# A change to a kernel

A Trainium2 kernel in raw Bass. Each change is traced through the code before it is run; then its result is given, and at the end why.

## The inputs

From the reference program:

~~~python
D_MODEL = 1024
BATCH = 1
SEQ = 512
DEPTH = 2
DEC_BATCH = 8
DEC_SEQ = 1
PAST_LEN = 256
PAGE_SIZE = 128
N_MIXERS = 2
N_HEADS = 16
HEAD_DIM = 64
N_KV = 4
GROUP = N_HEADS // N_KV
Q_DIM = N_HEADS * HEAD_DIM
KV_DIM = N_KV * HEAD_DIM
ROT_DIM = HEAD_DIM // 4
ROPE_THETA = 500000.0
D_FF = 2816
BLOCK = 64
N_SEL = 8
WINDOW = 512
CMP_HIDDEN = 128
FORCE = 1.0e4
N_IDX = 8
IDX_DIM = 64
DSA_TOPK = 256
Q_BLOCK = 128
NSA_COLS = Q_DIM + 6 * KV_DIM + 3 * N_HEADS
DSA_COLS = Q_DIM + 2 * KV_DIM + N_IDX * IDX_DIM + IDX_DIM + N_IDX
RMS_EPS = 1e-6
NEG = -1e30
kernel_name = 'nsa_dsa_macaron_hybrid_step'
_drawn_inputs = setup_inputs
def setup_inputs(seed: int = 0) -> dict:
    key = jax.random.key(seed)
    ks = jax.random.split(key, 20)
    n_a = len(range(0, DEPTH, N_MIXERS))
    n_b = len(range(1, DEPTH, N_MIXERS))
    n_pages = PAST_LEN // PAGE_SIZE
    n_used = DEC_BATCH * n_pages
    n_pool = n_used + n_used // 4
    win_buf = min(WINDOW, PAST_LEN)
    f32 = jnp.float32
    nrm = lambda k, shape, sc: jax.random.normal(k, shape, f32) * sc
    page_table = jax.random.permutation(ks[7], n_pool)[:n_used].reshape(DEC_BATCH, n_pages).astype(jnp.int32)
    return {
        'x_prompt': nrm(ks[0], (BATCH, SEQ, D_MODEL), 1.0),
        'x_sample': nrm(ks[1], (DEC_BATCH, DEC_SEQ, D_MODEL), 1.0),
        'cache_nsa_cmp': nrm(ks[2], (n_a, n_pool, PAGE_SIZE, 2, N_KV, HEAD_DIM), 1.0),
        'cache_nsa_slc': nrm(ks[3], (n_a, n_pool, PAGE_SIZE, 2, N_KV, HEAD_DIM), 1.0),
        'state_nsa_win': nrm(ks[4], (n_a, DEC_BATCH, win_buf, 2, N_KV, HEAD_DIM), 1.0),
        'cache_dsa_kv': nrm(ks[5], (n_b, n_pool, PAGE_SIZE, 2, N_KV, HEAD_DIM), 1.0),
        'cache_dsa_idx': nrm(ks[6], (n_b, n_pool, PAGE_SIZE, IDX_DIM), 1.0),
        'page_table': page_table,
        'norm_g': 1.0 + nrm(ks[8], (DEPTH, 3, D_MODEL), 0.01),
        'w_ffn_in': nrm(ks[9], (DEPTH, 2, D_MODEL, 2 * D_FF), D_MODEL ** -0.5),
        'w_ffn_out': nrm(ks[10], (DEPTH, 2, D_FF, D_MODEL), D_FF ** -0.5),
        'w_nsa_in': nrm(ks[11], (n_a, D_MODEL, NSA_COLS), D_MODEL ** -0.5),
        'w_nsa_out': nrm(ks[12], (n_a, Q_DIM, D_MODEL), Q_DIM ** -0.5),
        'nsa_cmp_pos': nrm(ks[13], (n_a, BLOCK, 2, HEAD_DIM), 0.1),
        'nsa_cmp_w1': nrm(ks[14], (n_a, 2, BLOCK, HEAD_DIM, CMP_HIDDEN), (BLOCK * HEAD_DIM) ** -0.5),
        'nsa_cmp_w2': nrm(ks[15], (n_a, 2, CMP_HIDDEN, HEAD_DIM), CMP_HIDDEN ** -0.5),
        'w_dsa_in': nrm(ks[16], (n_b, D_MODEL, DSA_COLS), D_MODEL ** -0.5),
        'w_dsa_out': nrm(ks[17], (n_b, Q_DIM, D_MODEL), Q_DIM ** -0.5),
        'final_norm_g': 1.0 + nrm(ks[18], (D_MODEL,), 0.01),
    }
def setup_inputs(seed=0):
    import zlib
    import numpy as np
    out = dict(_drawn_inputs(seed))
    spreads = {}
    factors = {}
    for name, (base, spread) in spreads.items():
        noise = np.random.default_rng([zlib.crc32(name.encode()), seed]).standard_normal(out[name].shape)
        drawn = base * np.exp(spread * noise) if base else spread * noise
        out[name] = jnp.asarray(drawn.astype(out[name].dtype))
    for name, factor in factors.items():
        out[name] = (out[name] * factor).astype(out[name].dtype)
    return out
~~~

## The kernel

This version passes the check below. Parts that the changes do not touch are left out, as marked.

~~~python
from contextlib import ExitStack
import concourse.bass as bass
from concourse import mybir
F32 = mybir.dt.float32
FR = mybir.dt.float32r
BF16 = mybir.dt.bfloat16
I32 = mybir.dt.int32
ACT = mybir.ActivationFunctionType
ALU = mybir.AluOpType
AX = mybir.AxisListType
ds = bass.ds
P = 128
D = 1024
KC = D // P
TP = 512
TS = 8
T = TP + TS
# ... lines 18 to 21 left out
HEADS = 16
HD = 64
KV = 4
# ... lines 25 to 28 left out
SCALE = HD ** -0.5
# ... lines 30 to 33 left out
    def __init__(self):
        self.regions = []
        self.total = 0
    def add(self, name, count, src, cols, per=2):
# ... lines 38 to 43 left out
        self.nc, self.sig, self.stream, self.const, self.c_const = nc, sig, Stream(), const, consts
# ... lines 45 to 57 left out
        self.ident, self.causal_f, self.ones, self.cos = views["ident"], views["causal_f"], views["ones"], views["cos"]
        self.sin, self.cadd, self.c01, self.hsel = views["sin"], views["cadd"], views["c01"], views["hsel"]
        self.esel, self.hmask, self.bmask, self.rep = views["esel"], views["hmask"], views["bmask"], views["rep"]
# ... lines 61 to 67 left out
        self.a_lo_done, self.start_loaded, self.turned = sem("a_lo_done"), sem("start_loaded"), sem("turned")
# ... lines 69 to 76 left out
        self.h_hi = self.h_ctx.enter_context(self.nc.sbuf_tensor(f"h_hi_{self.h_n}", [P, KC, LOW + TS], FR, side="right"))
        self.h_lo = self.h_ctx.enter_context(self.nc.sbuf_tensor(f"h_lo_{self.h_n}", [P, KC, T], FR, side="right"))
# ... lines 79 to 83 left out
    for name, at, count, src, cols, per in e.stream.regions:
# ... lines 85 to 97 left out
        turns = (hi - at - k) // per
# ... lines 99 to 122 left out
def warm_up(e, pe, out, count):
    for _ in range(count):
        pe.matmul(out, e.ident_b[:, :], e.causal_b[:, :], start=True, stop=True)
# ... lines 126 to 160 left out
    def __init__(self, e, sb, y_ps, up_ps):
        self.e, self.y_ps, self.up_ps = e, y_ps, up_ps
        self.rows, self.gain_rows = sb("x_rows", [P, NT, D]), sb("gain_rows", [7 * KC, P])
        self.squares, self.sumsq, self.spread = sb("start_squares", [P, D]), sb("start_sumsq", [P, NT]), sb("rs_diag", [P, T])
# ... lines 165 to 272 left out
    def __init__(self, e, sb, gate_ps, up_ps, y_ps, x_base):
        self.e, self.x_base = e, x_base
        self.y, self.rows, self.last_sq = sb("y", [P, KC, T]), sb("y_rows", [P, NT, D]), sb("last_sq", [P, NT * P])
        self.tiles = (gate_ps, up_ps, y_ps[0], y_ps[1], gate_ps)
        self.stat = y_ps[1][:, 1, 0:NT]
        self.n, self.sums, self.scratch = e.norm_n + 1, sums_of(e) + KC - 1, sb("root_of_eps", [P, 1])
# ... lines 279 to 289 left out
        def turn(t, first, last):
            rows = P if t < 4 else TS
            for k in range(first, last):
                pe.wait_ge(e.y_done, k + 1)
                m = pe.transpose(self.tiles[t][0:rows, k // 4, k % 4 * P:(k % 4 + 1) * P], self.y[:, k, t * P:t * P + rows],
                                 e.ident[:, :])
                if k % 4 == 3:
                    m.then_inc(e.row_turned, 1)
# ... lines 298 to 353 left out
    layer, which = n // 2, n % 2
# ... lines 355 to 357 left out
        def src_in(pair, side, at, half=half):
            return w_in[:, :, ds(at(pair * P + (side * DFF + half * FH * P)), P)]
        def src_out(pair, side, at, half=half):
# ... lines 361 to 363 left out
def ffn(e, n, norm, x_base):
# ... lines 365 to 369 left out
    with ExitStack() as ctx:
# ... lines 371 to 384 left out
        block = ctx.enter_context(nc.Block())
        @block.sync
        def _(sp):
            if begin:
                begin.sync(sp)
            load_units(e, sp, in0[0] + 2, min(end + 2, e.stream.total))
            if finish:
                finish.sync(sp)
        @block.gpsimd
        def _(pool):
            if begin:
                begin.gpsimd(pool)
            square_last(e, pool)
            square_sum_pool(e, pool, x_base + KC)
# ... lines 399 to 524 left out
        def _(dve):
            def strip_of(b, q, f, j):
# ... lines 527 to 533 left out
                dst, hi = (a_lo[:, j, :], a_hi[:, j, :]) if isinstance(j, int) else (a_lo[:, ds(j, 1), :], a_hi[:, ds(j, 1), :])
# ... lines 535 to 540 left out
            def x_of(half, u, side, q, i):
# ... lines 542 to 547 left out
                dve.scalar_tensor_tensor(xi, y_ps[side][:, :, 0:TH], 0.5, xi, ALU.mult, ALU.add).then_inc(e.x_done, 1)
# ... lines 549 to 612 left out
class Signal:
    def __init__(self, sem):
        self.sem, self.base = sem, 0
    def wait(self, eng, n):
        eng.wait_ge(self.sem, n + self.base)
class Chain:
    def __init__(self, eng, mark):
        self.eng, self.mark, self.n = eng, mark, 0
# ... lines 621 to 624 left out
def projection_regions(e, name, w, cols, groups):
    view = w.rearrange("(k p) n -> p k n", p=P)
    def src(group, side, at):
# ... lines 628 to 633 left out
def projection(e, name, norm, z, groups, cols, cached):
# ... lines 635 to 638 left out
    with ExitStack() as ctx:
        z_low = ctx.enter_context(nc.sbuf_tensor(f"{name}_z_low", [TS, 512], F32))
        banks = [ctx.enter_context(nc.psum_tensor(f"{name}_z_ps{t}", [P, 512], F32)) for t in range(NT)]
# ... lines 642 to 647 left out
        block = ctx.enter_context(nc.Block())
        @block.sync
        def _(sp):
            cached.load_small(sp)
            for u in range(u0 + 2, u1 + 3):
                load_units(e, sp, u, u + 1)
                for n in cached.turns_of(u - u0):
                    if n < 18:
                        cached.load_page(sp, n - 2)
                if u == u1:
                    for i in range(2):
                        cached.load_w1(sp, i)
        @block.gpsimd
        def _(pool):
            square_last(e, pool)
            pool.memset(e.h_hi[:, :, T:LOW].bitcast(F32), 0.0).then_inc(pads.sem, 1)
            pool.memset(z[:, NT - 1, :], 0.0).then_inc(pads.sem, 1)
            for g in range(groups):
                z_act.wait(pool, g * 3 + 3)
                row = z[0:TS, NT - 1, g * 512:(g + 1) * 512]
                pool.tensor_tensor(row, row, z_low[:, :], ALU.add).then_inc(low_added.sem, 1)
# ... lines 669 to 738 left out
        def in_of(g, t, first=0):
# ... lines 740 to 744 left out
        def _(act):
            def evacuate(g, t):
# ... lines 747 to 757 left out
                act.activation(out_of(g, t), in_of(g, t), ACT.Copy, scale=e.rs_col[:, t:t + 1]).then_inc(z_act.sem, 1)
            build_h_act(e, act, norm)
            def spread(u):
                for n in cached.turns_of(u):
                    if n % 2 == 1:
                        cached.spread(act, n, lambda dst, src: act.activation(dst, src, ACT.Copy))
# ... lines 764 to 787 left out
        def _(dve):
# ... lines 789 to 795 left out
            def spread(u):
                for n in cached.turns_of(u):
                    if n % 2 == 0:
                        cached.spread(dve, n, dve.tensor_copy)
# ... lines 800 to 841 left out
def split_hi4(e, act, base, g, side):
# ... lines 843 to 845 left out
    act.activation(e.w_hi[slot][:, 0:1024], e.w_stage[slot][:, 0:1024], ACT.Copy).then_inc(e.hi_done, 1)
# ... lines 847 to 858 left out
def rope_products(chain, eng, *args):
    v, c4, s4, tc, ts_ = rope_parts(*args)
    chain(eng.tensor_tensor(tc, v[:, :, :, 0:16], c4, ALU.mult))
    chain(eng.tensor_tensor(ts_, v[:, :, :, 0:16], s4, ALU.mult))
def rope_sums(chain, eng, *args):
    v, _, _, tc, ts_ = rope_parts(*args)
    chain(eng.tensor_tensor(v[:, :, :, 0:8], tc[:, :, :, 0:8], ts_[:, :, :, 8:16], ALU.subtract))
    chain(eng.tensor_tensor(v[:, :, :, 8:16], tc[:, :, :, 8:16], ts_[:, :, :, 0:8], ALU.add))
# ... lines 867 to 912 stand in the diff
    return m
def copy_job(job, prompt_ps, sample_ps, copy):
    _, dst, scale = job
    copy(dst[:, 0:TP], prompt_ps[:, :], scale)
    return copy(dst[:, TP:T], sample_ps[:, 0:TS], scale)
# ... lines 918 to 924 stand in the diff
    M = 4 * S
    PT = 2560
    with ExitStack() as ctx:
        def sb(n, shape, dt=F32):
            return ctx.enter_context(nc.sbuf_tensor(f"{name}_{n}", shape, dt))
        def ps(n, shape):
            return ctx.enter_context(nc.psum_tensor(f"{name}_{n}", shape, F32))
        probs = [[sb(f"p{i}{par}", [P, (i + 1) * P]) for par in range(2)] for i in range(4)]
        probs_t = [sb(f"pt{k}", [P, PT]) for k in range(2)]
        neg_max, sums, weight = sb("neg_max", [P, 4, 2]), sb("sums", [P, 4, 2]), sb("weight", [P, 4, 2])
        masked = any(b.bias is None for b in branches)
        diagonal = sb("diagonal", [P, TP]) if masked else None
        s_ps = [ps(f"s_ps{k}", [P, 2, 512]) for k in range(2)]
        t_ps = [ps(f"t_ps{k}", [P, 512]) for k in range(2)]
        o_ps = [ps(f"o_ps{k}", [P, 512]) for k in range(2)]
        s_ready, max_done, p_ready, weight_done, scaled, t_ready, act_copied, dve_copied, pv_done, o_act, o_dve = e.sig(
# ... lines 941 to 946 stand in the diff
        def turns_through(m, par):
            return 6 * (m // 4) + (1, 2, 3 + par, 5 + par)[m % 4]
        def block_at(i, kc, par):
            return kc * P if par == 0 else (i - kc) * P
# ... lines 951 to 958 left out
        def _(sp):
            prefetch(sp)
        def mask_of(b, i):
            if branches[b].bias is None:
                return diagonal[:, TP - (i + 1) * P:TP]
            return branches[b].bias[:, i, 0:(i + 1) * P]
        @block.gpsimd
        def _(pool):
# ... lines 967 to 976 stand in the diff
                    gate = branches[b].gate
                    by = 1.0 if gate is None else gate[0][:, i, 3 * head + gate[1]:3 * head + gate[1] + 1]
                    pool.tensor_scalar(probs[i][par][:, :], probs[i][par][:, :], weight[:, i, par:par + 1], by,
                                       ALU.mult, ALU.mult).then_inc(scaled.sem, 1)
        @block.tensor
        def _(pe):
            def scores(m):
                i, b, p = m % 4, m // 4 % nb, m // (4 * nb)
                width, bank = (i + 1) * P, s_ps[m % 2]
# ... lines 986 to 992 left out
            def turn(m):
                s, i = m // 4, m % 4
                for g, pars in groups_of(i):
                    if 6 * s + g >= 2:
                        if g == 3:
                            act_copied.wait(pe, s + 1)
                        else:
                            dve_copied.wait(pe, 5 * s + (-1, 0, 1, 0, 2, 3)[g])
                    scaled.wait(pe, 2 * m + pars[-1] + 1)
                    for par in pars:
                        at = par * (i + 1) * P if len(pars) == 2 else 0
                        for kc in range(i + 1):
                            to = at + block_at(i, kc, par)
                            mm = pe.transpose(t_ps[g % 2][:, to:to + P], probs[i][par][:, kc * P:(kc + 1) * P], e.ident[:, :])
                    mm.then_inc(t_ready.sem, 1)
            def o_free(s):
                p = s // nb
                if p >= 2:
                    o_act.wait(pe, p - 1)
                    o_dve.wait(pe, p - 1)
            def compressed_values(s):
# ... lines 1014 to 1019 stand in the diff
            def values(s, kc):
                p, b = s // nb, s % nb
                if kc == 0:
                    act_copied.wait(pe, s + 1)
                    dve_copied.wait(pe, 5 * s + 5)
                    if b == 0 and compressed is None:
                        o_free(s)
                for par in range(2):
                    mm = pe.matmul(o_ps[p % 2][par * HD:(par + 1) * HD, kc * P:512],
                                   branches[b].v_of(kc, 2 * (p // 4) + par), moving(s, kc, par),
# ... lines 1030 to 1042 stand in the diff
                    if i == 1 and (s - 1) % nb == 0 and compressed is not None:
                        compressed_values(s - 1)
                    if i == 2:
                        values(s - 1, 0)
                    if i == 3:
# ... lines 1048 to 1056 left out
        def _(act):
            def exp(m):
                i = m % 4
                for par in range(2):
                    max_done.wait(act, 2 * m + par + 1)
                    act.activation(probs[i][par][:, :], probs[i][par][:, :], ACT.Exp, bias=neg_max[:, i, par:par + 1],
                                   scale=-1.0, accum_out=sums[:, i, par:par + 1]).then_inc(p_ready.sem, 1)
            def copy(s):
# ... lines 1065 to 1067 left out
                for par in range(2):
                    ins = act.activation(pt_of(s, 1, par), t_ps[1][:, par * 256:(par + 1) * 256].rearrange("p (k n) -> p k n", n=P),
                                         ACT.Copy)
                ins.then_inc(act_copied.sem, 1)
            def output(p):
                pv_done.wait(act, nb * p + nb)
# ... lines 1074 to 1085 stand in the diff
                    output((s - 1) // nb - 1)
            for p in range((S - 2) // nb, 8):
                output(p)
        @block.vector
        def _(dve):
            def maximum(m):
                i, b = m % 4, m // 4 % nb
# ... lines 1093 to 1104 left out
            def copy(m):
# ... lines 1106 to 1108 left out
                for g, pars in groups_of(i):
                    t_ready.wait(dve, 6 * s + g + 1)
                    if i == 0:
                        dst = bass.AP(probs_t[s % 2], 0, [[PT, P], [2048, 2], [1, P]])
                    else:
                        dst = pt_of(s, i, pars[0])
                    k = len(pars) * (i + 1)
                    dve.tensor_copy(dst, t_ps[g % 2][:, 0:k * P].rearrange("p (k n) -> p k n", n=P)).then_inc(dve_copied.sem, 1)
            def output(p):
                pv_done.wait(dve, nb * p + nb)
# ... lines 1119 to 1124 stand in the diff
                s, i = m // 4, m % 4
                if m < M:
# ... lines 1127 to 1132 stand in the diff
                    copy(m - 1)
                if i == 1 and s >= 2 and (s - 1) % nb == 0:
                    output((s - 1) // nb - 1)
            for p in range((S - 2) // nb, 8):
                output(p)
# ... lines 1138 to 1140 left out
def out_projection(e, name, norm, ot, x_base):
# ... lines 1142 to 1146 left out
    with ExitStack() as ctx:
        ot_hi = ctx.enter_context(nc.sbuf_tensor(f"{name}_ot_hi", [P, KC, T], FR))
        ot_lo = ctx.enter_context(nc.sbuf_tensor(f"{name}_ot_lo", [P, KC, T], FR))
        y_ps = [ctx.enter_context(nc.psum_tensor(f"{name}_y_ps{i}", [P, 2, 512], F32)) for i in range(2)]
        hi_done, lo_done = e.sig("o_hi_done", "o_lo_done")
        block = ctx.enter_context(nc.Block())
        @block.sync
        def _(sp):
            load_units(e, sp, u0 + 2, min(u0 + KC + 2, e.stream.total))
        @block.gpsimd
        def _(pool):
            square_sum_pool(e, pool, x_base)
# ... lines 1159 to 1180 left out
        def _(act):
            for k in range(KC):
                act.activation(ot_hi[:, k, :], ot[:, k, :], ACT.Copy).then_inc(hi_done.sem, 1)
            split_hi(e, act, u0 + 1, 0, KC * P)
            for q in range(1, KC // 2):
                for side in range(2):
                    split_hi(e, act, u0 + side, q, KC * P)
                if ahead:
                    for k in (2 * q - 2, 2 * q - 1):
                        act.wait_ge(e.x_done, x_base + k + 1)
                        h_hi_of(e, act, norm, k)
            split_hi(e, act, u0 + KC, 0, e.cols_of(u0 + KC))
            if ahead:
                act.wait_ge(e.x_done, x_base + KC - 1)
                h_hi_of(e, act, norm, KC - 2)
        @block.vector
        def _(dve):
            for k in range(KC):
                hi_done.wait(dve, k + 1)
                dve.tensor_tensor(ot_lo[:, k, :], ot[:, k, :], ot_hi[:, k, :].bitcast(F32), ALU.subtract).then_inc(lo_done.sem, 1)
# ... lines 1201 to 1225 left out
NB, PB = 41, 8
PAIRS = 32
W1_PAIRS = 8
W1_UNITS = 2 * PAIRS // W1_PAIRS
class Cached:
    def __init__(self, e, kt, w2, pos_rows, pages):
        self.e, self.kt, self.w2, self.pos_rows = e, kt, w2, pos_rows
        self.pages = [pages[:, i, :] for i in range(4)]
        self.w1 = [pages[:, 2 * i:2 * i + 2, :].rearrange("p a n -> p (a n)") for i in range(2)]
        self.w1_in, (self.w1_used,) = e.sig(*[f"cmp_w1_landed{i}" for i in range(4)]), e.sig("cmp_w1_used")
        self.pos_in, self.turned, self.even_done, self.odd_done = e.sig("cmp_pos_landed", "cmp_turned", "cmp_even_done", "cmp_odd_done")
        self.page_in = e.sig(*[f"cmp_page_landed{i}" for i in range(4)])
        self.banks = None
# ... lines 1239 to 1245 left out
    def load_page(self, sp, i):
        e = self.e
        page = sp.value_load(e.table[0:1, i:i + 1], min_val=0, max_val=e.cache_nsa_cmp.shape[1] - 1)
        if i >= 4:
            self.turned.wait(sp, 2 + i - 3)
        sp.dma_start(self.pages[i % 4][:, :], e.cache_nsa_cmp[0, ds(page, 1)].rearrange("o p c k d -> (o p) (c k d)"))\
          .then_inc(self.page_in[i % 4].sem, 16)
    def load_w1(self, sp, u):
        e = self.e
        c, lg = u // (W1_UNITS // 2), u % (W1_UNITS // 2)
        if u < 2:
            self.turned.wait(sp, 2 + 14 + 2 * u)
# ... lines 1258 to 1264 left out
    def bank(self, n):
        return self.banks[n % len(self.banks)]
    def turn(self, pe, n, z=None):
        e, bank = self.e, self.bank(n)
        if n >= len(self.banks):
            self.emptied(pe, n - len(self.banks))
        if n < 2:
            self.pos_in.wait(pe, 48)
            m = pe.transpose(bank[:, 0:64], self.pos_rows[:, n, :, :].rearrange("p a d -> p (a d)"), e.ident[0:64, 0:64])
        elif n < 18:
            i = n - 2
            self.page_in[i % 4].wait(pe, 16 * (i // 4 + 1))
            for j in range(4):
                m = pe.transpose(bank[:, j * P:(j + 1) * P], self.pages[i % 4][:, j * P:(j + 1) * P], e.ident[:, :])
        else:
            col = 1024 + (n - 18) * P
            for t in range(4):
                m = pe.transpose(bank[:, t * P:(t + 1) * P], z[:, t, col:col + P], e.ident[:, :])
        m.then_inc(self.turned.sem, 1)
    def spread(self, eng, n, copy):
        self.turned.wait(eng, n + 1)
        done, bank, kt = (self.odd_done if n % 2 else self.even_done), self.bank(n), self.kt
        for par in range(2):
            for a in range(2):
                rows, to = slice(par * HD, (par + 1) * HD), slice(a * HD, (a + 1) * HD)
                if n < 2:
                    if par != a:
                        continue
                    dst = kt[rows, :, n, :, NB - 1].rearrange("p l k -> p k l")
                    src = bank[rows, a:64:2].unsqueeze(1).to_broadcast([HD, KV, PAIRS])
                elif n < 18:
                    b = PB + 2 * (n - 2)
                    dst = kt[to, :, :, :, b:b + 2].rearrange("p l c k n -> p (c k) n l")[:, par::2, :, :]
                    src = bank[rows, :].rearrange("p (j n l a) -> p j n l a", j=4, n=2, a=2)[:, :, :, :, a]
                else:
                    c, chunk = (n - 18) // 2, (n - 18) % 2
                    dst = kt[to, :, c, 2 * chunk + par, 0:PB].rearrange("p l n -> p n l")
                    src = bank[rows, :].rearrange("p (n l a) -> p n l a", n=PB, a=2)[:, :, :, a]
                ins = copy(dst, src)
        ins.then_inc(done.sem, 1)
def compress(e, z, cached, kc_t, vc_prompt, vc_sample, gates, g_bh, qt_raw, qs_raw, probs, k_cols, stores):
    nc = e.nc
    UNITS = W1_UNITS
    with ExitStack() as ctx:
        def sb(n, shape, dt=F32):
            return ctx.enter_context(nc.sbuf_tensor(f"cmp_{n}", shape, dt))
        def psb(n, shape=(P, 512)):
            return ctx.enter_context(nc.psum_tensor(f"cmp_{n}", list(shape), F32))
# ... lines 1313 to 1320 left out
        t_ps = [psb(f"t_ps{i}") for i in range(4)]
        pre_ps = [psb(f"pre_ps{c}") for c in range(2)]
        k_ps, v_ps = psb("k_ps"), psb("v_ps")
        st_ps, s_ps = t_ps[0:2], t_ps[2]
# ... lines 1325 to 1333 left out
        block = ctx.enter_context(nc.Block())
        @block.sync
        def _(sp):
            for u in range(2, UNITS):
                cached.load_w1(sp, u)
            out = e.nsa_cmp_p[0, 0].rearrange("(t p) c k d -> p t (c k d)", p=P)
            sp.dma_start(out, z[:, 0:4, 1024:1536]).then_inc(e.stored, 16)
            sp.dma_start(e.nsa_cmp_s[0].rearrange("b s c k d -> (b s) (c k d)"), z[0:TS, 4, 1024:1536]).then_inc(e.stored, 16)
            k_rot.wait(sp, 8)
            for dst, src in stores:
                sp.dma_start(dst, src).then_inc(e.stored, 16)
            sp.dma_start(e.nsa_win_s[0, :, 0:255], e.state_nsa_win[0, :, 1:256]).then_inc(e.stored, 16)
            e.stores += 3 + len(stores)
        @block.gpsimd
        def _(pool):
            pool.memset(kc_z[:, :, :], 0.0).then_inc(zeroed.sem, 1)
            chain = Chain(pool, k_rot)
            for col in k_cols:
                rope(chain, pool, z[:, :, col:col + KV * HD], KV, e.cos, e.sin, rope_k[0], rope_k[1])
            raw_act.wait(pool, 4)
            raw_dve.wait(pool, 4)
            spread_queries(Chain(pool, raw_spread), pool, qs_raw, qt_raw)
        @block.scalar
        def _(act):
# ... lines 1358 to 1365 left out
            for j in range(1, 8, 2):
# ... lines 1367 to 1369 left out
                copy_job(raw_jobs[j], t_ps[2], t_ps[3], copy).then_inc(raw_act.sem, 1)
# ... lines 1371 to 1373 left out
            act.activation(probs[:, :, :, :], probs[:, :, :, :], ACT.Exp).then_inc(e_done.sem, 1)
            gelu(1)
        @block.tensor
        def _(pe):
            def raw_job(j):
# ... lines 1379 to 1381 left out
                turn_job(e, pe, raw_jobs[j][0], t_ps[b], t_ps[b + 1]).then_inc(raw_turned.sem, 1)
# ... lines 1383 to 1388 left out
            def keys():
# ... lines 1390 to 1441 left out
        def _(dve):
# ... lines 1443 to 1448 left out
            for j in range(0, 8, 2):
# ... lines 1450 to 1452 left out
                copy_job(raw_jobs[j], t_ps[0], t_ps[1],
                         lambda o, x, s: dve.tensor_scalar(o, x, s, None, ALU.mult)).then_inc(raw_dve.sem, 1)
# ... lines 1455 to 1499 left out
def spread_queries(chain, pool, qs, q):
    chain(pool.memset(qs[:, :], 0.0))
    for c in range(2):
        for par in range(2):
            rows, at = slice(par * HD, (par + 1) * HD), 8 * c + 4 * par
            dst = qs[rows, c * 256:(c + 1) * 256].rearrange("p (b n) -> p b n", b=TS)[:, :, at:at + 4]
# ... lines 1506 to 1511 left out
def sample_loads(e, sp, rows, rows_of, landed, first, last, table=None):
    if first == 0:
        sp.wait_ge(e.stored, 16 * e.stores)
    for i in range(first, last):
# ... lines 1516 to 1520 left out
        src = rows_of(i, page)
        if len(rows[i].shape) == 3:
            src = src.rearrange("p (a s) -> p a s", a=2)
        sp.dma_start(rows[i], src).then_inc(landed[i % 4].sem, 16)
class SampleBranch:
    def __init__(self, rows, landed, kt_new, v_new, gate=None, bias=None):
        self.rows, self.landed, self.kt_new, self.v_new, self.gate, self.bias = rows, landed, kt_new, v_new, gate, bias
def samples(e, name, qs, branches, compressed, o_sample, prefetch=None):
    nc = e.nc
    nb = len(branches)
    R = TS * nb
    KEYS = 257
    with ExitStack() as ctx:
        def sb(n, shape, dt=F32):
            return ctx.enter_context(nc.sbuf_tensor(f"{name}_{n}", shape, dt))
        def psb(n):
            return ctx.enter_context(nc.psum_tensor(f"{name}_{n}", [P, 512], F32))
        kt = [sb(f"kt{g}", [P, 4, 2, KEYS]) for g in range(2)]
        prob, p_new = [sb(f"prob{g}", [P, KEYS]) for g in range(2)], sb("p_new", [P, 2, TS])
        p_t, p_nt = sb("p_t", [P, 512]), sb("p_nt", [TS, 2 * P])
# ... lines 1541 to 1543 left out
        k_ps, s_ps, o_ps = ([psb(f"{n}{i}") for i in range(2)] for n in ("k_ps", "s_ps", "o_ps"))
        t_ps, x_ps = psb("t_ps"), psb("x_ps")
        turned, k_dve, k_act, new_keys, s_ready, step, exp_done, p_ready = e.sig(
            "sample_k_turned", "sample_k_copied_dve", "sample_k_copied_act", "sample_new_keys", "sample_scores",
            "sample_step", "sample_exp_done", "sample_probs")
        p_turned, p_dve, p_act, pv_done, o_dve, o_act, o_turned = e.sig(
# ... lines 1550 to 1552 left out
        block = ctx.enter_context(nc.Block())
# ... lines 1554 to 1564 left out
            def _(sp):
                prefetch(sp)
        @block.gpsimd
        def _(pool):
            for n in range(2 * nb):
                k, g = n // 2, n % 2
                if k > 0:
                    s_ready.wait(pool, n - 1)
                pool.tensor_copy(kt[g][:, :, :, KEYS - 1], branches[k].kt_new[:, :, 4 * g:4 * g + 4].rearrange("p c j -> p j c"))\
                    .then_inc(new_keys.sem, 1)
        @block.tensor
        def _(pe):
            def turn_keys(n):
# ... lines 1578 to 1580 left out
                for half in range(2):
                    i = 2 * b + half
                    branches[k].landed[i % 4].wait(pe, 16 * (i // 4 + 1))
# ... lines 1584 to 1586 left out
                m.then_inc(turned.sem, 1)
# ... lines 1588 to 1604 left out
            def turn_probs(k):
# ... lines 1606 to 1616 left out
                m.then_inc(p_turned.sem, 1)
# ... lines 1618 to 1671 left out
        def copy_keys(eng, n, copy, mark):
            k, b = n // TS, n % TS
            turned.wait(eng, n + 1)
# ... lines 1675 to 1685 left out
        def _(act):
            def copy(dst, src):
                return act.activation(dst, src, ACT.Copy)
            def exp(k, g):
                step.wait(act, steps_to_max(k, g))
                if k > 0:
                    p_turned.wait(act, k)
                act.activation(prob[g][:, :], s_ps[g][:, 0:KEYS], ACT.Exp, bias=neg_max[:, g:g + 1], accum_out=r[:, g:g + 1])\
                   .then_inc(exp_done.sem, 1)
            def copy_probs(k):
                p_turned.wait(act, k + 1)
                if k > 0:
                    pv_done.wait(act, k)
                copy(p_t[:, 256:512], x_ps[:, 256:512]).then_inc(p_act.sem, 1)
# ... lines 1700 to 1716 left out
            pv_done.wait(act, nb)
            copy(o_rows[:, 1, :], o_ps[1][:, 0:256]).then_inc(o_act.sem, 1)
            place(act, copy, 1)
        @block.vector
        def _(dve):
# ... lines 1722 to 1730 left out
            def scale(k):
# ... lines 1732 to 1740 left out
            def copy_probs(k):
                p_turned.wait(dve, k + 1)
                if k > 0:
                    pv_done.wait(dve, k)
                copy(p_t[:, 0:256], t_ps[:, 0:256]).then_inc(p_dve.sem, 1)
# ... lines 1746 to 1774 left out
            pv_done.wait(dve, nb)
            copy(o_rows[:, 0, :], o_ps[0][:, 0:256]).then_inc(o_dve.sem, 1)
# ... lines 1777 to 1787 left out
def nsa(e):
    nc = e.nc
    with ExitStack() as mix:
        def sb(n, shape, dt=F32, ctx=mix):
            return ctx.enter_context(nc.sbuf_tensor(f"nsa_{n}", shape, dt))
        z = sb("z", [P, NT, NSA_COLS])
        gates, kc_t = sb("gates", [P, NT, 3 * HEADS]), sb("kc_t", [P, 2, 40])
        vc_prompt, vc_sample = sb("vc_prompt", [8, 256]), sb("vc_sample", [32, 256])
        g_bh = sb("g_bh", [P, 2, 3])
        k_cols, qs_raw = (1536, 2048), e.sq[:, 0:512]
        stores = []
        for i, (out_p, out_s) in enumerate(((e.nsa_slc_p, e.nsa_slc_s), (e.nsa_win_p, None))):
            v = out_p[0, 0].rearrange("(t p) c k d -> p t (c k d)", p=P)
            stores.append((v, z[:, 0:4, k_cols[i]:k_cols[i] + 512]))
            if out_s is not None:
# ... lines 1803 to 1814 stand in the diff
        qs = sb("qs", [P, 512], ctx=inner)
        early = sb("win_rows", [P, 5, 512], ctx=inner)
        kts = [sb(f"kt{i}", [P, 2, T], ctx=inner) for i in range(2)]
# ... lines 1818 to 1830 stand in the diff
        v_at = lambda i: lambda kc, kv: z[:, kc, k_cols[i] + 256 + kv * HD:k_cols[i] + 256 + (kv + 1) * HD]
        win_rows = [early[:, i, :] for i in range(5)]
        win_rows += [z[:, t, 1536:2560].rearrange("p (a s) -> p a s", a=2)[:, :, 0:256] for t in range(NT)]
        def slc_row(i, page):
            return e.cache_nsa_slc[0, ds(page, 1)].rearrange("o p c k d -> (o p) (c k d)")
# ... lines 1836 to 1845 stand in the diff
            win_rows += [late[:, i, :] for i in range(6)]
            samples(e, "snsa", qs, [SampleBranch(rows, landed[0], kts[0][:, :, TP:T], z[0:TS, 4, 1792:2048], g_bh[:, :, 1]),
                                    SampleBranch(win_rows, landed[1], kts[1][:, :, TP:T], z[0:TS, 4, 2304:2560], g_bh[:, :, 2])],
                    (qs_raw, kc_t, vc_sample, g_bh[:, :, 0]), ot[:, :, TP:T],
                    lambda sp: sample_loads(e, sp, win_rows, win_row, landed[1], 10, 16))
        inner.close()
        out_projection(e, "nsa", 2, ot, e.x_rows)
# ... lines 1853 to 1859 left out
def dsa_front(e, z, qt, kt, bias, s_s):
    nc = e.nc
    u0, first = e.stream.start("dsa.rest"), e.stream.start("dsa.qi")
# ... lines 1863 to 1872 left out
    with ExitStack() as ctx:
        def sb(n, shape, dt=F32):
            return ctx.enter_context(nc.sbuf_tensor(f"dsa_{n}", shape, dt))
# ... lines 1876 to 1883 left out
        banks = [ctx.enter_context(nc.psum_tensor(f"dsa_z_ps{t}", [P, 512], F32)) for t in range(NT)]
# ... lines 1885 to 1897 left out
        block = ctx.enter_context(nc.Block())
# ... lines 1899 to 1907 left out
        def _(sp):
            load_units(e, sp, u0 + 2, first + 4)
            for i in range(16):
                page = sp.value_load(e.table[0:1, i:i + 1], min_val=0, max_val=e.cache_dsa_idx.shape[1] - 1)
                sp.dma_start(pages[:, i, :], e.cache_dsa_idx[0, ds(page, 1)].rearrange("o p d -> (o p) d")).then_inc(pages_in.sem, 16)
            load_units(e, sp, first + 4, first + UNITS + 2)
            ki_rot.wait(sp, 4)
            sp.dma_start(e.dsa_idx_p[0, 0].rearrange("(t p) d -> p t d", p=P), z[:, 0:4, 2048:2112]).then_inc(e.stored, 16)
            sp.dma_start(e.dsa_idx_s[0].rearrange("b s d -> (b s) d"), z[0:TS, 4, 2048:2112]).then_inc(e.stored, 16)
            k_rot.wait(sp, 8)
            k_rot_dve.wait(sp, 4)
            z_act.wait(sp, evacuated(NT - 1, 3) + 4)
            kv = e.dsa_kv_p[0, 0].rearrange("(t p) c k d -> p t (c k d)", p=P)
            for t in range(4):
                sp.dma_start(kv[:, t, :], z[:, t, 1024:1536]).then_inc(e.stored, 16)
            sp.dma_start(e.dsa_kv_s[0].rearrange("b s c k d -> (b s) (c k d)"), z[0:TS, 4, 1024:1536]).then_inc(e.stored, 16)
            e.stores += 7
        @block.gpsimd
        def _(pool):
# ... lines 1927 to 1951 left out
            pool.tensor_scalar(wi[:, :, :], z[:, :, 2112:2120], IDX_SCALE, None, ALU.mult).then_inc(wi_done.sem, 1)
# ... lines 1953 to 1998 left out
        def _(pe):
# ... lines 2000 to 2041 left out
            def x_free(job):
                (x_act if by_act(job - 1) else x_dve).wait(pe, jobs_of(by_act(job - 1), job - 1))
# ... lines 2044 to 2050 left out
            def turn(job, col, n):
                x_free(job)
                for t in range(4):
                    m = pe.transpose(x0[0:n, t * P:(t + 1) * P], z[:, t, col:col + n], e.ident[:, :])
                m.then_inc(x_turned.sem, 1)
# ... lines 2056 to 2376 left out
        bias_s, qt, kt, bias = sb("bias_s", [TS, 257]), sb("qt", [P, 8, T]), sb("kt", [P, 2, T]), sb("bias", [P, 4, TP], BF16)
# ... lines 2378 to 2393 left out
        ot, inner = sb("ot", [P, 8, T]), mix.enter_context(ExitStack())
# ... lines 2395 to 2424 left out
    rep = np.zeros((P, P), np.float32)
    rep[n, i] = 1
# ... lines 2427 to 2456 left out
        def sig(*names):
            for name in names:
                if name not in signals:
                    signals[name] = Signal(ctx.enter_context(nc.semaphore(name)))
            return [signals[name] for name in names]
# ... lines 2462 to 2482 left out
        e.sq, e.sumsq = sb("sq", [P, T]), sb("sumsq", [P, NT * P])
# ... lines 2484 to 2515 left out
~~~

## The check

Each version is built for the chip and then run in the instruction-level simulator with its race detector on. The run must end, and the outputs must be finite and agree with the reference within bounds. A version can fail by a data race, a semaphore race, a deadlock, NaN or inf, wrong values, a read of memory that it has not written, or a refusal by the build. The simulator fills memory that was never written with NaN and refuses most reads of bytes that still belong to an earlier tile.

## Change 1, to the kernel above

~~~diff
--- before.py
+++ after.py
@@ -867,46 +867,72 @@
 def rope(chain, eng, *args):
     rope_products(chain, eng, *args)
     rope_sums(chain, eng, *args)
-def turn_stage(e, name, jobs, probs, p_t, vc_prompt, v_bd):
-    nc = e.nc
-    with ExitStack() as ctx:
-        ps = [ctx.enter_context(nc.psum_tensor(f"{name}_turn_ps{i}", [P, 512], F32)) for i in range(6)]
-        t_ps, v_ps = (ctx.enter_context(nc.psum_tensor(f"{name}_{n}", [P, 512], F32)) for n in ("ca_t_ps", "ca_v_ps"))
-        turned, read_act, read_dve, p_turned, v_ready = e.sig("qk_turned", "turn_read_act", "turn_read_dve", "ca_turned",
-                                                              "ca_values_spread")
-        block = ctx.enter_context(nc.Block())
-        @block.tensor
-        def _(pe):
-            for i in range(4):
-                m = pe.transpose(t_ps[:, i * P:(i + 1) * P], probs[:, i, :, :].rearrange("p h n -> p (h n)"), e.ident[:, :])
-            m.then_inc(p_turned.sem, 1)
-            pe.matmul(v_ps[:, 0:256], e.rep[0:8, :], vc_prompt[0:8, :], start=True, stop=True).then_inc(v_ready.sem, 1)
-            for i, (src, _, _) in enumerate(jobs):
-                if i >= 3:
-                    (read_act if (i - 3) % 2 else read_dve).wait(pe, (i - 3) // 2 + 1)
-                b = 2 * (i % 3)
-                turn_job(e, pe, src, ps[b], ps[b + 1]).then_inc(turned.sem, 1)
-        @block.scalar
-        def _(act):
-            p_turned.wait(act, 1)
-            act.activation(p_t, t_ps[:, :], ACT.Copy)
-            for i in range(1, len(jobs), 2):
-                turned.wait(act, i + 1)
-                copy_job(jobs[i], ps[2 * (i % 3)], ps[2 * (i % 3) + 1],
-                         lambda o, x, s: act.activation(o, x, ACT.Copy, scale=s)).then_inc(read_act.sem, 1)
-        @block.vector
-        def _(dve):
-            for i in range(0, len(jobs), 2):
-                turned.wait(dve, i + 1)
-                copy_job(jobs[i], ps[2 * (i % 3)], ps[2 * (i % 3) + 1],
-                         lambda o, x, s: dve.tensor_scalar(o, x, s, None, ALU.mult)).then_inc(read_dve.sem, 1)
-            v_ready.wait(dve, 1)
-            for kv in range(KV):
-                dve.tensor_tensor(v_bd[:, 4 * kv:4 * kv + 4, :],
-                                  v_ps[:, kv * HD:(kv + 1) * HD].unsqueeze(1).to_broadcast([P, 4, HD]),
-                                  e.hsel[:, 4 * kv:4 * kv + 4].unsqueeze(2).to_broadcast([P, 4, HD]), ALU.mult)
-    for s, n in ((turned, len(jobs)), (read_act, len(jobs) // 2), (read_dve, (len(jobs) + 1) // 2)):
-        s.base += n
+class Opening:
+    JOBS, FIRST = 9, 3
+    def __init__(self, e, z, k_cols, kts, qt, probs, p_t, vc_prompt, v_bd):
+        self.e, self.z, self.kts, self.qt, self.probs, self.p_t = e, z, kts, qt, probs, p_t
+        self.vc_prompt, self.v_bd = vc_prompt, v_bd
+        self.keys = [[(k_cols[b] + c * P, kts[b][:, c, 0:TP]) for b in range(2)] for c in range(2)]
+        q = [(j * P, qt[:, j, 0:TP]) for j in range(8)]
+        self.first = self.keys[0] + q[0:1]
+        self.later = q[1:4] + self.keys[1] + q[4:8]
+        self.turned, self.read_act, self.read_dve, self.aux_turned, self.spread_done = e.sig(
+            "qk_turned", "turn_read_act", "turn_read_dve", "ca_turned", "ca_values_spread")
+    def bind(self, s_ps, o_ps):
+        self.first_ps = [s_ps[0][:, 0, :], s_ps[0][:, 1, :], s_ps[1][:, 0, :]]
+        self.p_ps, self.job_ps = o_ps
+    def turn(self, pe, col, bank):
+        for t in range(4):
+            m = pe.transpose(bank[:, t * P:(t + 1) * P], self.z[:, t, col:col + P], self.e.ident[:, :])
+        m.then_inc(self.turned.sem, 1)
+    def first_turns(self, pe):
+        for (col, _), bank in zip(self.first, self.first_ps):
+            self.turn(pe, col, bank)
+        self.read_act.wait(pe, 2)
+        self.read_dve.wait(pe, 1)
+    def aux_turns(self, pe):
+        e, z = self.e, self.z
+        for i in range(4):
+            m = pe.transpose(self.p_ps[:, i * P:(i + 1) * P], self.probs[:, i, :, :].rearrange("p h n -> p (h n)"), e.ident[:, :])
+        m.then_inc(self.aux_turned.sem, 1)
+        pe.matmul(self.job_ps[:, 0:256], e.rep[0:8, :], self.vc_prompt[0:8, :], start=True, stop=True)
+        for i, col in enumerate([self.keys[c][b][0] for b in range(2) for c in range(2)] + [j * P for j in range(8)]):
+            m = pe.transpose(self.job_ps[:, 256 + TS * i:256 + TS * (i + 1)], z[0:TS, 4, col:col + P], e.ident[0:TS, 0:TS])
+        m.then_inc(self.aux_turned.sem, 1)
+    def job(self, pe, n):
+        if n == 0:
+            self.spread_done.wait(pe, 1)
+        else:
+            self.read_act.wait(pe, 3 + n)
+        self.turn(pe, self.later[n][0], self.job_ps)
+    def scale_of(self, col):
+        return SCALE if col < HEADS * HD else 1.0
+    def first_copies_act(self, act):
+        for i in (0, 2):
+            self.turned.wait(act, i + 1)
+            col, dst = self.first[i]
+            act.activation(dst, self.first_ps[i], ACT.Copy, scale=self.scale_of(col)).then_inc(self.read_act.sem, 1)
+    def probs_copy(self, act):
+        self.aux_turned.wait(act, 1)
+        act.activation(self.p_t, self.p_ps[:, :], ACT.Copy).then_inc(self.read_act.sem, 1)
+    def job_copy(self, act, n):
+        self.turned.wait(act, self.FIRST + n + 1)
+        col, dst = self.later[n]
+        act.activation(dst, self.job_ps[:, :], ACT.Copy, scale=self.scale_of(col)).then_inc(self.read_act.sem, 1)
+    def first_copy_dve(self, dve):
+        self.turned.wait(dve, 2)
+        dve.tensor_copy(self.first[1][1], self.first_ps[1]).then_inc(self.read_dve.sem, 1)
+    def spread(self, dve):
+        e = self.e
+        self.aux_turned.wait(dve, 2)
+        for kv in range(KV):
+            dve.tensor_tensor(self.v_bd[:, 4 * kv:4 * kv + 4, :],
+                              self.job_ps[:, kv * HD:(kv + 1) * HD].unsqueeze(1).to_broadcast([P, 4, HD]),
+                              e.hsel[:, 4 * kv:4 * kv + 4].unsqueeze(2).to_broadcast([P, 4, HD]), ALU.mult)
+        for b in range(2):
+            dve.tensor_copy(self.kts[b][:, :, TP:T], self.job_ps[:, 256 + 2 * TS * b:256 + 2 * TS * (b + 1)].rearrange("p (c n) -> p c n", c=2))
+        dve.tensor_scalar(self.qt[:, :, TP:T], self.job_ps[:, 256 + 4 * TS:256 + 12 * TS].rearrange("p (j n) -> p j n", j=8),
+                          SCALE, None, ALU.mult).then_inc(self.spread_done.sem, 1)
 def turn_job(e, pe, src, prompt_ps, sample_ps):
     for t in range(NT):
         m = pe.transpose(prompt_ps[:, t * P:(t + 1) * P] if t < NT - 1 else sample_ps[:, 0:P], src(t), e.ident[:, :])
@@ -918,7 +944,7 @@
 class Branch:
     def __init__(self, kt, v_of, bias=None, gate=None):
         self.kt, self.v_of, self.bias, self.gate = kt, v_of, bias, gate
-def attention(e, name, qt, branches, compressed, ot, prefetch, aside=None, prepare=None):
+def attention(e, name, qt, branches, compressed, ot, prefetch, aside=None, prepare=None, opening=None):
     nc = e.nc
     nb = len(branches)
     S = 8 * nb
@@ -941,6 +967,9 @@
             "scores_ready", "max_done", "probs_ready", "weight_done", "probs_scaled", "probs_turned", "act_copied",
             "dve_copied", "pv_done", "o_read_act", "o_read_dve")
         masks_set, = e.sig("masks_set")
+        JOB_AT = 3
+        if opening is not None:
+            opening.bind(s_ps, o_ps)
         block = ctx.enter_context(nc.Block())
         def groups_of(i):
             return ((0, (0, 1)),) if i == 0 else ((1, (0, 1)),) if i == 1 else ((2 * i - 2, (0,)), (2 * i - 1, (1,)))
@@ -967,10 +996,10 @@
             if masked:
                 pool.memset(diagonal[:, 0:TP - P], 0.0).then_inc(masks_set.sem, 1)
                 pool.tensor_copy(diagonal[:, TP - P:TP], e.causal_f[:, :]).then_inc(masks_set.sem, 1)
-            if prepare is not None:
-                prepare(pool)
             for m in range(M):
                 i, b, p = m % 4, m // 4 % nb, m // (4 * nb)
+                if m == 8 and prepare is not None:
+                    prepare(pool)
                 for par in range(2):
                     weight_done.wait(pool, 2 * m + par + 1)
                     head = 8 * (p // 4) + 4 * par + p % 4
@@ -1014,6 +1043,11 @@
                 p = s // nb
                 p_t, v_bd = compressed
                 o_free(s)
+                if p == 0:
+                    opening.read_act.wait(pe, 3)
+                    opening.spread_done.wait(pe, 1)
+                if p == 1:
+                    opening.read_act.wait(pe, 3 + opening.JOBS)
                 for par in range(2):
                     head = 8 * (p // 4) + 4 * par + p % 4
                     pe.matmul(o_ps[p % 2][par * HD:(par + 1) * HD, :], v_bd[:, head, :], p_t, start=True, stop=False)
@@ -1030,13 +1064,22 @@
                                    start=kc == 0 and b == 0 and compressed is None, stop=b == nb - 1 and kc == 2)
                 if kc == 2:
                     mm.then_inc(pv_done.sem, 1)
-            warm_up(e, pe, o_ps[0][:, 0:P], 64)
+            if opening is None:
+                warm_up(e, pe, o_ps[0][:, 0:P], 64)
+            else:
+                opening.first_turns(pe)
             scores(0)
             scores(1)
+            if opening is not None:
+                opening.aux_turns(pe)
             for m in range(M + 1):
                 s, i = m // 4, m % 4
                 if m + 2 < M:
+                    if opening is not None and m + 2 == 4 * nb:
+                        opening.read_act.wait(pe, 3 + 1)
                     scores(m + 2)
+                if opening is not None and 0 <= m - JOB_AT < opening.JOBS:
+                    opening.job(pe, m - JOB_AT)
                 if m >= 1:
                     turn(m - 1)
                 if m >= 5:
@@ -1074,12 +1117,18 @@
                 g = p % 4
                 act.activation(ot[g % 2 * HD:(g % 2 + 1) * HD, 4 * (p // 4) + g // 2, 0:TP], o_ps[p % 2][0:HD, :], ACT.Copy)\
                    .then_inc(o_act.sem, 1)
+            if opening is not None:
+                opening.first_copies_act(act)
             exp(0)
             exp(1)
+            if opening is not None:
+                opening.probs_copy(act)
             for m in range(M + 1):
                 s, i = m // 4, m % 4
                 if m + 2 < M:
                     exp(m + 2)
+                if opening is not None and 0 <= m - JOB_AT < opening.JOBS:
+                    opening.job_copy(act, m - JOB_AT)
                 if i == 2:
                     copy(s)
                 if i == 1 and s >= 2 and (s - 1) % nb == 0:
@@ -1119,6 +1168,8 @@
                 g = p % 4
                 dve.tensor_copy(ot[g % 2 * HD:(g % 2 + 1) * HD, 4 * (p // 4) + 2 + g // 2, 0:TP], o_ps[p % 2][HD:P, :])\
                    .then_inc(o_dve.sem, 1)
+            if opening is not None:
+                opening.first_copy_dve(dve)
             maximum(0)
             maximum(1)
             for m in range(M + 1):
@@ -1127,6 +1178,8 @@
                     weigh(m)
                 if m + 2 < M:
                     maximum(m + 2)
+                if m == 1 and opening is not None:
+                    opening.spread(dve)
                 if aside is not None:
                     aside(dve, m)
                 if m >= 1 and i != 2:
@@ -1803,12 +1856,11 @@
                 stores.append((out_s[0].rearrange("b s c k d -> (b s) (c k d)"), z[0:TS, 4, k_cols[i]:k_cols[i] + 512]))
             else:
                 stores.append((e.nsa_win_s[0, :, 255].rearrange("b c k d -> b (c k d)"), z[0:TS, 4, k_cols[i]:k_cols[i] + 512]))
-        turns = mix.enter_context(ExitStack())
         with ExitStack() as ctx:
             kt, w2 = sb("cmp_kt", [P, PAIRS, 2, KV, NB], ctx=ctx), sb("cmp_w2_rows", [P, 2, HD], ctx=ctx)
             cached = Cached(e, kt, w2, sb("cmp_pos_rows", [64, 2, 2, HD], ctx=ctx), sb("cmp_pages", [P, 4, 512], ctx=ctx))
             projection(e, "nsa", 1, z, 5, NSA_COLS, cached)
-            probs = turns.enter_context(nc.sbuf_tensor("nsa_ca_probs", [P, 4, HEADS, 8], F32, side="right"))
+            probs = e.sumsq[:, 0:TP].rearrange("p (i h n) -> p i h n", i=4, n=8)
             qt_raw = ctx.enter_context(nc.sbuf_tensor("nsa_qt_raw", [P, 8, T], F32, side="right"))
             compress(e, z, cached, kc_t, vc_prompt, vc_sample, gates, g_bh, qt_raw, qs_raw, probs, k_cols, stores)
         ot, inner = sb("ot", [P, 8, T]), mix.enter_context(ExitStack())
@@ -1818,13 +1870,10 @@
         att = inner.enter_context(ExitStack())
         p_t, last_rows = e.rms[:, 0:TP], e.rs[:, 0:512]
         qt, v_bd = sb("qt", [P, 8, T], ctx=att), sb("v_bd", [P, HEADS, HD], ctx=att)
-        jobs = [(lambda t, c=c, i=i: z[:, t, k_cols[i] + c * P:k_cols[i] + (c + 1) * P], kts[i][:, c, :], 1.0)
-                for i in range(2) for c in range(2)]
-        jobs += [(lambda t, j=j: z[:, t, j * P:(j + 1) * P], qt[:, j, :], SCALE) for j in range(8)]
+        opening = Opening(e, z, k_cols, kts, qt, probs, p_t, vc_prompt, v_bd)
         q_spread, = e.sig("sample_q_spread")
-        turn_stage(e, "nsa", jobs, probs, p_t, vc_prompt, v_bd)
-        turns.close()
         def prepare(pool):
+            opening.spread_done.wait(pool, 1)
             spread_queries(Chain(pool, q_spread), pool, qs, qt)
         rows = [z[:, i // 3, i % 3 * 512:(i % 3 + 1) * 512] for i in range(15)] + [last_rows]
         landed = [e.sig(*[f"sample_{n}_landed{i}" for i in range(4)]) for n in ("slc", "win")]
@@ -1836,10 +1885,12 @@
         def win_row(i, page):
             return e.state_nsa_win[0, i // 2, (i % 2) * P:(i % 2 + 1) * P].rearrange("p c k d -> p (c k d)")
         def prefetch(sp):
+            opening.turned.wait(sp, opening.FIRST + opening.JOBS)
+            opening.aux_turned.wait(sp, 2)
             sample_loads(e, sp, rows, slc_row, landed[0], 0, 16, e.table)
             sample_loads(e, sp, win_rows, win_row, landed[1], 0, 10)
         attention(e, "nsa_att", qt, [Branch(kts[i], v_at(i), None, (gates, 1 + i)) for i in range(2)], (p_t, v_bd), ot, prefetch,
-                  prepare=prepare)
+                  prepare=prepare, opening=opening)
         att.close()
         with ExitStack() as ctx:
             late = sb("win_late", [P, 6, 512], ctx=ctx)
~~~

### Trace

1. Hunks in order.
 - `turn_stage` goes, with its 8 PSUM banks, its block and three base bumps. `Opening` arrives, with signals `turned`, `read_act`, `read_dve`, `aux_turned`, `spread_done`.
 - `attention` gains `opening`, `JOB_AT = 3` and `bind` to `s_ps`/`o_ps`.
 - Pool: `prepare` moves to m == 8.
 - PE: waits in `compressed_values`; `first_turns` in place of `warm_up`; `aux_turns`; a wait before scores(8); `job` at m = 3..11.
 - ACT: two first copies, `probs_copy`, nine job copies. DVE: one first copy, `spread` at m == 1.
 - `nsa`: `probs` becomes a view of `e.sumsq`; `prepare` and `prefetch` gain waits.

2. Counts. `first` is keys c=0 of both branches plus q0, which is 3. `later` is q1..q3, two keys c=1 and q4..q7, which is 9 = JOBS. `turned` ends at 12. `read_act` is 1, 2 from the first copies, 3 from `probs_copy`, and 4..12 from jobs 0..8. Every increment of it comes from ACT in queue order, so each value names one copy.

3. First turns. Banks are `s_ps[0][:,0]`, `s_ps[0][:,1]` and `s_ps[1][:,0]`; a [P,2,512] F32 tensor spans two banks, so these are three separate banks. ACT reads the first after `turned` 1 and the third after 3; DVE reads the second after 2. PE writes a later bank meanwhile, so no bank is shared. Could scores(0) overwrite a bank being read? PE waits `read_act` 2 and `read_dve` 1 first. The same waits cover the writes of `kts[0]`, `kts[1]` (c=0) and q0.

4. Aux turns. `o_ps[0]` takes four 128-column transposes and then `aux_turned` 1. `o_ps[1]` takes the value matmul in 0:256 and twelve [128, 8] transposes at 256 + 8i, up to 352, then `aux_turned` 2. The input `z[0:8, 4, col:col+128]` and identity [8, 8] match in partitions. A start flag clears bits only, and nothing accumulates here, so packing the bank is safe, as the Trainium skill's PSUM page says of `first_mm`. ACT reads `o_ps[0]` while PE writes only `o_ps[1]`.

5. Index match in `spread`. The list order is b outer, c inner, so i = 2b + c. The copy for b reads 256 + 16b, as (c, 8): correct. The q entries start at i = 4, 256 + 32 = 256 + 4·TS, and end at 352 = 256 + 12·TS, with SCALE. Key columns 1536 and up get scale 1.0 through `scale_of`; q columns below 1024 get SCALE. These match the removed jobs.

6. Does the single increment on the last `spread` instruction cover the four `v_bd` products? The Trainium skill's PSUM page calls the VectorE queue strict FIFO, and the passing code signals a pair of copies by the last one (`copy_job`, `Cached.spread`) under the same race detector. The tensor operands are one PSUM and one SBUF (`hsel`), so neither the one-PSUM-input rule nor the two-SBUF-quadrant hang applies.

7. Jobs on `o_ps[1]`. job(0) waits `spread_done` 1, after the last DVE read. job(n) waits `read_act` 3 + n, which is the copy of job n − 1. Middle: job(4) at m=7 waits 7 = job 3 copied. Last: job(8) at m=11 waits 11. compressed_values for p=1 comes at s=3, i=1, m=13, and waits 12, so bank `o_ps[1]` is free then. For p=0, at m=5, it waits 3 (`p_t` written, `o_ps[0]` read) and `spread_done`. Both banks close.

8. Are q and keys ready for each scores call? Within the hidden `scores` lines the chunk is taken to be p, which `spread_queries` and the pair layout support. scores(8) starts p=1, issued at m=6, and waits 4 = q1. scores(16), at m=14, needs q2 (job 1); PE has already waited for 12 at m=13. c=1 keys are first needed at p=4, m=30. All covered.

9. Deadlock trace. Before the loop PE needs only first copies, which wait on PE's own earlier turns. DVE at m=1 runs weigh(1), maximum(3), then `spread` with `aux_turned` 2; scores(3) is at PE m=1, before job(0) at m=3. ACT at m=3 runs exp(5), which needs scores(5), issued at PE m=3 ahead of job(0); then job_copy(0) takes `turned` 4. PE job(1) at m=4 needs that copy. In general job(k−3) at m=k needs ACT's m=k−1, whose exp(k+1) needs scores(k+1) at PE m=k−1. `copy(0)` on ACT at m=2 needs turn(1) at PE m=2, before any job. At m=11, ACT's exp(13) has scores(13) ahead of job(8). Output work by ACT begins at m=13. No cycle.

10. Pool. At m=8 `prepare` waits `spread_done`, produced at DVE m=1, then reads the sample tail of `qt`. Pool has already done m=0..7, so PE and ACT are not held before then. `qs` is next read in `samples`, a later block. It does not touch PSUM.

11. SP prefetch overwrites z columns 0:1536 and the K columns 1536:1792 and 2048:2304, all of which are transposed from in this block. The new waits `turned` 12 and `aux_turned` 2 cover every turn, including the z row t=4. V columns 1792.. and 2304.. are not targets. `sample_loads` still waits on `e.stored`. `last_rows` is `e.rs`, which nothing in `Opening` uses. Closed.

12. `probs` in `e.sumsq[:, 0:512]` of [P, 640]. 4·16·8 = 512, and each i slice is contiguous. Is the sum of squares still wanted? It feeds norm 1 in the projection, whose block ends before `compress`, and `e.rms`, `e.rs` and `e.sq` are already reused as scratch. The next visible writer is `square_sum_pool` in `out_projection`; its first step is left out, but the buffer held the preceding norm's sum anyway, so it has to start fresh. Columns past 520 stay untouched. The last read of `probs` is the aux transposes, well before. The right-side allocation that went shrinks the space used.

13. Removed base bumps: `qk_turned`, `turn_read_act` and `turn_read_dve` are used once in the printed lines, and the old `ca_turned` was never bumped either. The DSA call passes no `opening`; its `compressed` is None by the printed conditions' design, so the `opening.` uses there are not reached. Whether a left-out line calls `turn_stage` is not shown; the printed `nsa` call is replaced. Dropping `warm_up` leaves no unread bank: `p_ps` is written whole, and only 0:352 of `job_ps` is read before a full turn writes it.

14. Weighing: no fault was found. The riskiest new access is the reuse of `o_ps[1]` for jobs and then for p=1 output, closed by `opening.read_act.wait(pe, 3 + opening.JOBS)`; next is the prefetch over z, closed by `opening.turned.wait(sp, opening.FIRST + opening.JOBS)`. The residual doubt is the hidden use of `sumsq`. The forecast is a pass.

Verdict before the run: it passes the check (chance of passing: 86 in 100).

### Result

The version passed the check. It also gave the right result on a Trainium2 chip.

## Why change 1 passed

A near version failed with a data race:

~~~text
RaceCondition: Single-core race (core 0)
WRITE(nsa_z) without proper synchronization with prior op READ(nsa_z) which is PE instruction #4059, but this WRITE is only synchronized with PE instructions through #4050. The current op is SDMA packets on HWDGE queue of SP (qSPDynamicHW) engines 0,1,2,3,4,5,6,7,8,9,10,11,12,13,14,15 (#127 on engine 0).
Prior Instruction I-4118 :  PE Matmult out=[dt.float32@nsa_att_s_ps1_set:[[1024, 128], [1, 128]]] in=[dt.float32@const_set:[[1184, 128], [1, 128]], dt.float32@nsa_z_set:[[13040, 128], [1, 128]]] start_tensor_calc=True stop_tensor_calc=True is_transpose=True tile_size=(128, 128) tile_position=(0, 0) 
[cut]
~~~

From that version to this one:

~~~diff
--- before.py
+++ after.py
@@ -1886,4 +1886,6 @@
             return e.state_nsa_win[0, i // 2, (i % 2) * P:(i % 2 + 1) * P].rearrange("p c k d -> p (c k d)")
         def prefetch(sp):
+            opening.turned.wait(sp, opening.FIRST + opening.JOBS)
+            opening.aux_turned.wait(sp, 2)
             sample_loads(e, sp, rows, slc_row, landed[0], 0, 16, e.table)
             sample_loads(e, sp, win_rows, win_row, landed[1], 0, 10)
~~~

The riskiest place is `prefetch`. It loads sample rows over `z[:, t, 0:1536]` and over columns 1536:1792 and 2048:2304; all of these but 1024:1536 are columns that the transposes now read inside this block. Before the change `turn_stage` did those reads in its own earlier block; `Opening` moves them beside SP's loads, and `e.stored` counts DMAs, not PE reads.

`opening.turned.wait(sp, opening.FIRST + opening.JOBS)` waits for 12: three first turns and nine jobs, each incrementing on its last transpose. `opening.aux_turned.wait(sp, 2)` covers the twelve sample transposes of row t=4.

The near version lacks exactly these two lines. Its message names an SP DMA write of `nsa_z` against PE #4059, a transpose of `nsa_z` into `nsa_att_s_ps1`. That destination is the third first turn, q0 at column 0. The write was ordered only through PE #4050. The message does not say which load wrote; likely row 0, whose `z[:, 0, 0:512]` holds those columns.

The rule is in the code and the message: a write must wait for the engine that still reads. The Trainium skill's DMA page agrees that the issuing sequencer does the waiting.

The shared `o_ps` banks are kept by `spread_done` and the `read_act` waits at 3, 3 + n and 12. The version passed the check and a chip; no chip run of the near version is shown.

The trace in hindsight. The forecast was right. Step 11 decided it: it names the overwritten z columns and both waits. Step 14 ranks this access second, behind the reuse of `o_ps[1]`.

Step 4 is false in "PE writes only `o_ps[1]`": `probs_copy` follows exp(1), when PE may already write `s_ps` or `t_ps`; other banks, and `opening.read_act.wait(pe, 3)` keeps `o_ps[0]`. Step 11 is false in "all of which are transposed from in this block": `prefetch` overwrites columns 1024:1536 too, but `Opening` transposes only 0:1024, 1536:1792 and 2048:2304. The wait for `turned` 12 is needed for those.

Steps resting on left-out lines or a guess include 8 (chunk taken to be p), 10 (what `spread_queries` reads), 12 (`square_sum_pool` starting fresh) and 13 (DSA's `compressed` being None, no other `turn_stage` call). The pass settles these as far as the check's inputs reach.

To carry over. When reads of a buffer move from an earlier block into one where another queue's DMA overwrites it, check that the DMA's issuer waits on a count covering every moved read, auxiliary transposes included.
